# A change to a kernel

A Trainium2 kernel in Tile. Each change is traced through the code before it is run; then its result is given, and at the end why.

## The inputs

From the reference program:

~~~python
D_MODEL = 1024
BATCH = 1
SEQ = 256
DEPTH = 1
RET_WIDTH = D_MODEL
RET_HEADS = 8
RET_HEAD_DIM = RET_WIDTH // RET_HEADS
RET_CHUNK = 128
ROPE_BASE = 10000.0
LRU_WIDTH = D_MODEL
LRU_BLOCKS = 8
LRU_BLOCK_DIM = LRU_WIDTH // LRU_BLOCKS
LRU_C = 8.0
CONV_WIDTH = 4
MIX_WIDTH = RET_WIDTH + LRU_WIDTH
IN_SPLITS = (RET_WIDTH, 2 * RET_WIDTH, 3 * RET_WIDTH, 4 * RET_WIDTH, 4 * RET_WIDTH + LRU_WIDTH)
IN_WIDTH = 4 * RET_WIDTH + 2 * LRU_WIDTH
NORM_EPS = 1e-6
D_MIX = D_MODEL
HEAD_DIM = 64
ATTN_WIDTH = D_MIX // 2
CONV_WIDTH_2 = D_MIX // 4
POOL_WIDTH = D_MIX - ATTN_WIDTH - CONV_WIDTH_2
N_ATTN_HEADS = ATTN_WIDTH // HEAD_DIM
POOL_WINDOWS = (2, 4, 8, 16)
N_POOL_GROUPS = len(POOL_WINDOWS)
POOL_GROUP = POOL_WIDTH // N_POOL_GROUPS
CONV_K = 3
MOBA_BLOCK = 256
MOBA_TOP_K = 3
NUM_BUCKETS = 32
MAX_DISTANCE = 1024
D_FF = ((8 * D_MODEL // 3 + 255) // 256) * 256
IN_COLS = 3 * ATTN_WIDTH + 3 * CONV_WIDTH_2 + POOL_WIDTH
DEEPNORM_ALPHA = (2.0 * DEPTH) ** 0.25
def setup_inputs(seed=0):
    out = dict(first_inputs(seed))
    for name, value in second_inputs(seed + 1).items():
        if name != "x":
            out[name + "_2"] = value
    for name, value in third_inputs(seed + 2).items():
        if name != "x":
            out[name + "_3"] = value
    return out
def setup_inputs(seed=0):
    import zlib
    import numpy as np
    out = dict(_drawn_inputs(seed))
    spreads = {}
    factors = {'conv_b': 3.721,
     'gate_a_b': 8.0,
     'gate_x_b': 8.0,
     'mem_norm_3': 8.0,
     'ffn1_norm_3': 5.315,
     'xattn_norm_3': 8.0,
     'ffn2_norm_3': 5.523,
     'rwkv_w1_3': 8.0,
     'rwkv_w2_3': 8.0,
     'rwkv_a0_3': 6.872,
     'rwkv_k_k_3': 8.0,
     'rwkv_k_a_3': 5.341,
     'rwkv_ln_w_3': 6.423,
     'rwkv_ln_b_3': 8.0,
     'gmlp_v_norm_3': 33.467,
     'gmlp_b_s_3': 5.336}
    for name, (base, spread) in spreads.items():
        noise = np.random.default_rng([zlib.crc32(name.encode()), seed]).standard_normal(out[name].shape)
        drawn = base * np.exp(spread * noise) if base else spread * noise
        out[name] = __import__('jax').numpy.asarray(drawn.astype(out[name].dtype))
    for name, factor in factors.items():
        out[name] = (out[name] * factor).astype(out[name].dtype)
    return out
~~~

## The kernel

This version passes the check below. Parts that the changes do not touch are left out, as marked.

~~~python
import math
from contextlib import ExitStack
import numpy as np
import concourse.bass as bass
import concourse.tile as tile
from concourse import mybir
from concourse._compat import with_exitstack
F32 = mybir.dt.float32
R32 = mybir.dt.float32r
F16 = mybir.dt.float16
I32 = mybir.dt.int32
AF = mybir.ActivationFunctionType
ALU = mybir.AluOpType
AX = mybir.AxisListType
P = 128
T = 256
# ... lines 17 to 62 left out
def _rope():
    inv = 10000.0 ** (-np.arange(0, P, 2, dtype=np.float64) / P)
    ang = np.arange(T, dtype=np.float64)[None, :] * inv[:, None]
# ... lines 66 to 86 left out
def _pool_counts():
    pos = np.arange(1, T + 1, dtype=np.float32)
    rows = [np.repeat((np.float32(1) / np.minimum(pos, np.float32(w)))[None], 64, 0) for w in (2, 4, 8, 16)]
    a = np.concatenate(rows).reshape(2, P, T).transpose(1, 0, 2)
# ... lines 91 to 113 left out
def blocks_of(i):
    w = {}
    a = i["w_in"]
    for n, key in enumerate(("in_q", "in_k", "in_v", "in_gr", "in_x", "in_gl")):
        part = a[:, n * D:(n + 1) * D]
        w[key] = _groups(part) if key == "in_v" else _tiles(part)
# ... lines 120 to 162 left out
def arrays_of(i):
# ... lines 164 to 166 left out
    out["vecs"] = np.ascontiguousarray(np.concatenate([_vec(i[n]) for n, _ in VECS], 1))
# ... lines 168 to 186 left out
class Block:
# ... lines 188 to 195 left out
    def both(self, s):
        h, o = divmod(s.start, WB // 2)
        return self.parts[h][:, :, o:o + s.stop - s.start]
class Pair:
# ... lines 200 to 206 left out
    def hi(self, k, n=None, i=0):
        k, o = divmod(k, 4)
        return self.parts[k][:, o if n is None else slice(o, o + n), i]
# ... lines 210 to 213 left out
class Net:
# ... lines 215 to 236 left out
        self.pre, self.post, self.raws, self.wait = [], [], 2, False
        self.sent, self.clock, self.queue, self.idle = {0: 0.0}, 0.0, 0.0, 1.0
    def nm(self, s):
        self.n += 1
        return f"{s}_{self.n}"
# ... lines 242 to 258 left out
    def psum(self, tag="d", bufs=4, cols=512):
        return self.pp.tile([P, cols], F32, tag=tag, name=self.nm("ps" + tag), bufs=bufs)
# ... lines 261 to 288 left out
        self.later(1, f, post=True)
    def chain(self, *fs):
        for i, f in enumerate(fs):
            self.later(i + 1, f)
    def later(self, n, f, post=False):
        (self.post if post else self.pre).append([n, f])
# ... lines 295 to 309 left out
    def _dma(self, chunks=1):
        key, j = self.plan[self.dma_i]
        t = self.slot([P, WB])
        n = WB // chunks
        for c in range(chunks):
            self.nc.sync.dma_start(t[:, c * n:(c + 1) * n], self.io["w_" + key][j][:, c * n:(c + 1) * n])
# ... lines 316 to 321 left out
    def _split(self):
# ... lines 323 to 327 left out
        s = slice(part * WB // 2, (part + 1) * WB // 2)
# ... lines 329 to 367 left out
    def take(self, key, hold=False, both=True):
        i = self.take_i
        assert self.plan[i][0] == key, (self.plan[i], key)
        if not hold:
            self.done()
        self._need(i, int(both))
# ... lines 374 to 395 left out
    def mul(self, out, w, x, k, first, last, wide=False):
        mm = self.nc.tensor.matmul
        self.clock += 0.43 if len(w) == 1 else 0.3 if wide else 0.32
        self.idle = 0.0
        if len(w) == 1:
            mm(out[:, :T], w[0], x[:, k], start=first, stop=last)
            return
        if wide:
            mm(out, w[0], x.two(k), start=first, stop=False)
        else:
            mm(out[:, :T], w[0], x.hi(k), start=first, stop=False)
            mm(out[:, :T], w[0], x.lo(k), start=False, stop=False)
        mm(out[:, :T], w[1], x.hi(k), start=False, stop=last)
    def mul_tok(self, out, x, k, t, block, s, first, last):
        mm = self.nc.tensor.matmul
# ... lines 411 to 413 left out
        ts = slice(t * P, (t + 1) * P)
        if block.whole is not None:
            mm(out, x[:, k, ts], block[s][0], start=first, stop=last)
            return
        hi, lo = x.hi(k)[:, ts], x.lo(k)[:, ts]
        if wide:
            w = block[s]
            mm(out, hi, w[0], start=first, stop=False)
            mm(out, hi, w[1], start=False, stop=False)
            mm(out, lo, w[0], start=False, stop=last)
        else:
            mm(out, hi, block.both(s), start=first, stop=False)
            mm(out[:, :T], lo, block[s][0], start=False, stop=last)
    def linear(self, key, x, kt, mt, evict, drain=True, late=None, extra=None, before=None, spare=2, wide=False):
        n0 = {8: 4, 16: 2}.get(kt, 0) if late is None else late
        extra = extra or (1 if kt > 8 else 4)
        if n0:
            blocks = [self.take(key, hold=b > 0) for b in range(n0 * kt // 16)]
            ps = [self.psum("xd"[m >= spare]) for m in range(n0)]
            for k in range(kt):
                if before:
                    before(k)
                for m in range(n0):
                    b, j = divmod(m * kt + k, 16)
                    s = slice(j * P, (j + 1) * P)
# ... lines 439 to 447 left out
        for m in range(n0, mt):
            ps = self.psum()
            for k in range(kt):
                j = m * kt + k
                if j % 16 == 0:
                    block = self.take(key, both=False)
                elif j % 16 == 8:
                    self.second()
                s = slice((j % 16) * P, (j % 16 + 1) * P)
# ... lines 457 to 466 left out
            if m < mt - 1:
                for _ in range(n):
# ... lines 469 to 474 left out
            if m == mt - 1:
                for _ in range(n):
# ... lines 477 to 482 left out
    def linear_tok(self, key, x, ng, evict, drain=True, every=2, late=False, extra=False):
        held = []
        for g in range(ng):
            ps = [self.psum() for _ in range(2)]
            for k in range(KD):
                if k % 4 == 0:
                    block = self.take(key, both=False)
                elif k % 4 == 2:
                    self.second()
                s = slice(k % 4 * 512, (k % 4 + 1) * 512)
# ... lines 493 to 522 left out
    def rms_start(self, gname, g0=0, halves=True, final=False, want="rows"):
# ... lines 524 to 549 left out
    def rms_stats(self, st, at=2, short=False):
        if st["want"] != "rows":
# ... lines 552 to 561 left out
            if at:
                self.later(at, cols)
# ... lines 564 to 567 left out
            at += 2
# ... lines 569 to 584 left out
        if at:
            self.later(at, run)
# ... lines 587 to 591 left out
        ps = self.psum("x")
# ... lines 593 to 596 left out
    def setup(self):
# ... lines 598 to 600 left out
        ps = self.psum("x")
        for _ in range(self.WARM):
# ... lines 603 to 607 left out
        key, j = self.plan[0]
        self.raw[0] = self.slot([P, WB])
        tiles = lambda a: a.rearrange("p (m k c) -> p m k c", m=2, k=KD)
        for a, b in self.STEPS:
            nc.sync.dma_start(xf[:, a * T:b * T], io["x0"][:, a * T:b * T])
            nc.sync.dma_start(tiles(self.raw[0])[:, :, a:b], tiles(io["w_" + key][j])[:, :, a:b])
# ... lines 614 to 622 left out
        for _ in range(2):
            self._dma()
        self.ident, self.mean = misc[:, :P], misc[:, P:]
        self.one = self.const([P, 1], tag="one")
        nc.gpsimd.memset(self.one, 1.0)
        self.act(self.one, self.one)
    def block1(self):
# ... lines 630 to 660 left out
        self.hl[0].parts = [self.slot([P, 2, WB // 2], R32) for _ in range(2)]
        for a, b in self.STEPS:
            for k in range(a, b):
                self.split(x[:, k], xp.hi(k), xp.lo(k), self.col("norm_in_g", k))
            for m, t in enumerate(self.hl[0].parts):
                s = slice(a * P, b * P)
# ... lines 667 to 698 left out
        def ev_x(m, ps):
# ... lines 700 to 702 left out
            for j, ps in held:
                nc.vector.tensor_mul(xr[:, j], ps[:, :T], r)
                at = 2 if m > 4 else 1 + j // 2
                self.later(at, lambda j=j: last(j))
                self.later(at + 1, lambda j=j: taps(j))
                self.later(at + 2, lambda j=j: gate(j))
# ... lines 709 to 746 left out
        for n, at in enumerate((7, 9, 11, 14, 16, 19, 21, 23)):
            self.later(at, lambda n=n: scan(n))
# ... lines 749 to 788 left out
        def attend(h, pt):
# ... lines 790 to 794 left out
            at = lambda t: room[1][:, t, h * P:(h + 1) * P]
            def copy():
                for t in range(2):
                    self.act(at(t), po[:, t * P:(t + 1) * P], accum_out=mu[:, 2 * h + t:2 * h + t + 1])
                self.ts(mu[:, 2 * h:2 * h + 2], mu[:, 2 * h:2 * h + 2], -1.0 / P)
            def squares():
                for t in range(2):
                    i = 2 * h + t
                    self.act(self.tmp("t")[:, :P], at(t), AF.Square, bias=mu[:, i:i + 1], accum_out=gv[:, i:i + 1])
# ... lines 804 to 826 left out
        def gate_out(k, ps, other):
# ... lines 828 to 830 left out
            def silu():
                o[0] = other()
                self.act(g, g, AF.Silu)
            def out():
                nc.vector.tensor_mul(g, o[0], g)
                self.split(g, yp.hi(k), yp.lo(k), lazy=True)
# ... lines 837 to 861 left out
    def ln_finish(self, st, gname, bname, nxt=None, units=(2, 2, 2)):
# ... lines 863 to 867 left out
        ps = self.psum("x")
# ... lines 869 to 881 left out
        ps = self.psum("x")
# ... lines 883 to 909 left out
        self.rms_stats(nxt, at=3)
    def mem_start(self):
# ... lines 912 to 916 left out
        def end():
            self.drop(m)
            r = self.rms_stats(st, at=0)
# ... lines 920 to 925 left out
        self.later(8, end, post=True)
        self.mem_dram = self.pd.tile([2, P, WB], F32, name="mem_dram", tag="mem_dram")
        self.fill_n = 0
    def fill(self, n=1):
        out = []
        x = self.mem["xp"]
        for u in range(self.fill_n, self.fill_n + n):
# ... lines 933 to 939 left out
            if u < 8:
                for k in range(KD):
                    s = slice((u % 2 * 8 + k) * P, (u % 2 * 8 + k + 1) * P)
                    self.mul(ps, self.mem_w[s], x, k, k == 0, k == KD - 1, wide=True)
                out.append(lambda u=u, ps=ps: self.merge(self.mem_k[:, u], ps))
            else:
                g, t = divmod(u - 8, 2)
                for k in range(KD):
                    self.mul_tok(ps, x, k, t, self.mem_w, slice(k * 256, (k + 1) * 256), k == 0, k == KD - 1)
# ... lines 949 to 966 left out
    def mem_load(self):
        self.mem_k, self.mem_v = self.slot([P, KD, T]), self.slot([P, 2, D])
        for i, t in enumerate((self.mem_k, self.mem_v)):
# ... lines 970 to 975 left out
        row = self.tmp("e", 512, bufs=4)[:8, :384]
# ... lines 977 to 983 left out
    def block2(self, st):
# ... lines 985 to 1004 left out
        v, at = vat[:, :2], vat[:, 2:]
# ... lines 1006 to 1009 left out
        S = self.tmp("asum", [P, 8, 2], bufs=1)
        mx = self.tmp("amax", [P, 8, 2], bufs=1)
        def soft(h):
            s = slice(64 * (h % 2), 64 * (h % 2) + 64)
# ... lines 1014 to 1017 left out
            parts = ((0, slice(0, P)), (1, slice(P, 384)))
# ... lines 1019 to 1035 left out
        def attend(h, e):
# ... lines 1037 to 1041 left out
            def out():
                for t in range(2):
                    self.act(at[:, t, h * 64:(h + 1) * 64], po[:, t * 64:(t + 1) * 64], scale=S[:, h, t:t + 1])
# ... lines 1045 to 1047 left out
        def turned(m):
            pt = self.psum("x")
            for t in range(2):
                nc.tensor.transpose(pt[:, t * P:(t + 1) * P], at[:, t, m * P:(m + 1) * P], self.ident)
# ... lines 1052 to 1158 left out
    def swiglu(self, st, f, l, nxt):
# ... lines 1160 to 1163 left out
        rows = {}
        def ev(g, t, ps):
            s = rows[g, t] = self.tmp("t")
# ... lines 1167 to 1176 left out
        def turn(g):
# ... lines 1178 to 1182 left out
            for i in range(2):
                for t in range(2):
                    nc.tensor.transpose(pt[:, i * T + t * P:i * T + (t + 1) * P], rows[g, t][:, i * P:(i + 1) * P],
                                        self.ident)
            both = pt.rearrange("p (i t) -> p i t", i=2)
            hi, lo = hp.hi(m, 2), hp.lo(m, 2)
            rest = lambda: nc.vector.tensor_sub(lo, both, hi.bitcast(F32))
            if g < KF // 2 - 1:
                self.soon(lambda: nc.scalar.copy(hi, both))
                self.later(1, rest)
            else:
                nc.scalar.copy(hi, both)
# ... lines 1195 to 1205 left out
    def xattn(self, st, l, nxt):
# ... lines 1207 to 1210 left out
        S = self.tmp("xs", [P, 4, 2], bufs=1)
# ... lines 1212 to 1215 left out
        def soft(h):
# ... lines 1217 to 1227 left out
            def expo():
                for t in range(2):
                    s = slice(t * T, (t + 1) * T)
                    self.act(e[:, s], ps[:, s], AF.Exp, scale=rc16[:, t:t + 1], bias=mx[:, h, t:t + 1],
                             accum_out=S[:, h, t:t + 1])
            def scale():
                nc.vector.reciprocal(S[:, h], S[:, h])
                for t in range(2):
                    s = slice(t * T, (t + 1) * T)
# ... lines 1237 to 1274 left out
    def gmlp(self, st, nxt):
# ... lines 1276 to 1281 left out
        v = [self.slot([P, 2 * D]) for _ in range(2)]
# ... lines 1283 to 1303 left out
        def mix(m, u):
            pv = self.psum("x")
            for c in range(2):
                nc.tensor.matmul(pv[:, c * P:(c + 1) * P], v[c][:, m * P:(m + 1) * P], ws[:, m], start=True, stop=True)
            t = self.tmp("t")
            def out():
                self.stt(t.rearrange("p (c t) -> p c t", c=2), pv[:, :T].rearrange("p (c t) -> p c t", c=2),
                         self.col("gmlp_v_norm_3", m), bs[:, m:m + 1].to_broadcast([P, 2, P]), ALU.mult, ALU.add)
                nc.vector.tensor_mul(t, t, u)
                self.split(t, yp.hi(m), yp.lo(m), lazy=True)
# ... lines 1314 to 1329 left out
    def rwkv(self, st, nxt):
        nc, io, x, r = self.nc, self.io, self.x, st["r"]
        mm, mul, add = nc.tensor.matmul, ALU.mult, ALU.add
# ... lines 1333 to 1344 left out
        wl = [self.slot([P, WB]) for _ in range(3)]
        for t, n in zip(wl, ("lora1", "lora2", "lora3")):
            nc.sync.dma_start(t[:, :io[n].shape[1]], io[n])
        h, dx = self.slot([P, KD, T]), self.slot([P, KD, T])
        parts = lambda key: self.slot([P, KD, T]) if key in self.WHOLE else Pair(self, KD)
# ... lines 1350 to 1373 left out
        def inputs(k):
# ... lines 1375 to 1382 left out
            ts[k] = [self.tmp("t") for _ in range(3)]
            for u, i in zip(ts[k], (1, 4, 5)):
# ... lines 1385 to 1387 left out
        self.keep, self.wait = 2, True
# ... lines 1389 to 1398 left out
        def room():
            BK.extend(self.slot([P, 4, 2, 4, 64]) for _ in range(2))
# ... lines 1401 to 1406 left out
        psl, sums = [], []
# ... lines 1408 to 1410 left out
        def lora(k):
            if k == 0:
                psl.extend(self.psum("x") for _ in range(2))
            for n, (t, w, c) in enumerate(zip(ts.pop(k), (c1[:, k, :64], c1[:, k, 64:], g1[:, k]), (0, 64, P))):
                for s in range(2):
                    mm(psl[s][:, c:c + w.shape[1]], t[:, s * P:(s + 1) * P], w, start=k == n == 0, stop=k == 7,
                       skip_group_check=True)
# ... lines 1418 to 1430 left out
        def turn():
            pt = [self.psum("x") for _ in range(2)]
            for n, (c, w) in enumerate(((0, P), (P, P), (T, 32))):
# ... lines 1434 to 1441 left out
        def total(i, m, t, sl):
            if i == m == 0:
                sums.append(self.psum("x"))
            for s in range(2):
                c = i * 32 + s * 16 + 2 * m
                mm(sums[0][:, c:c + 2], t[:, s * P:(s + 1) * P], sl, start=True, stop=True)
        sqs = []
        def ev_k(m, ps):
            if m % 2 == 0:
                sqs.append(self.tmp("e", 512, bufs=4))
            sq = sqs[-1][:, m % 2 * T:m % 2 * T + T]
            nc.scalar.copy(outer(BK, m), q4(ps[:, :T]))
            self.act(inner(BK, m), q4(ps[:, :T]), scale=self.col("rwkv_k_k_3", m))
            self.act(sq, ps[:, :T], AF.Square, scale=self.col("rwkv_k_k_3", m))
            self.later(1, lambda: total(0, m, sq, sel))
        def norms(f):
            nv, n_, na = (nn[:, i, :, 8 * f:8 * f + 8] for i in range(3))
            self.ts(nv, sums[0][:, :32].rearrange("p (s h) -> p s h", s=2)[:, :, 8 * f:8 * f + 8], 1e-24, None, ALU.max)
            self.rsqrt(n_, nv, na)
            self.later(1, lambda: turn_norms(f))
        def turn_norms(f):
            ps = self.psum("x")
            for s in range(2):
                nc.tensor.transpose(ps[:8, s * P:(s + 1) * P], nn[:, 1, s, 8 * f:8 * f + 8], self.ident)
            self.soon(lambda: nc.scalar.copy(nt[:8, f], ps[:8, :T]))
        self.later(5, lambda: norms(0), post=True)
        self.later(9, lambda: norms(1), post=True)
        def lora2(m):
            ps, pa = self.psum("x"), self.psum("x")
            s = slice(1024 + m * P, 1024 + (m + 1) * P)
            mm(ps[:, :T], wl[0][:64, s], tw[:64, 0], start=True, stop=True)
            mm(pa[:, :T], wl[0][64:, s], tw[64:, 0], start=True, stop=True)
            ring = late[0]
            L, ta, ka = self.tmp("t"), ring[:, m % 3], ring[:, 3 + m % 5]
            kr, beta = outer(BK, m), inner(BK, m)
            ip = pe = None
            p4 = lambda i: pe[:, :, i:i + 64].rearrange("p (c e) s -> p c e s", e=2)
            def acts():
                self.act(L, ps[:, :T], AF.Tanh, scale=0.5, bias=w0h[:, m:m + 1])
                self.act(ta, pa[:, :T], AF.Tanh, scale=0.5, bias=a0h[:, m:m + 1])
                self.act(ka, ta, scale=kah[:, m:m + 1], bias=kb[:, m:m + 1])
                self.act(L, L, bias=self.one)
            def scan():
                nc.vector.tensor_tensor_scan(L, reset, L, 0.0, op0=mul, op1=add)
                nc.vector.tensor_mul(q4(ka), kr, q4(ka))
            def exps():
                nonlocal ip, pe
                ip, pe = self.tmp("t"), self.tmp("e", 512, bufs=4)[:, :260].rearrange("p (c s) -> p c s", c=4)
                nb = self.psum("x")
                mm(nb[:, :T], heads[:, m % 4], nt[:, m // 4], start=True, stop=True)
                self.soon(lambda: nc.vector.tensor_mul(beta, beta, q4(nb[:, :T])))
                nc.gpsimd.memset(pe[:, :, 0:1], 1.0)
                self.act(ip, L, AF.Exp, scale=NDEC / 2)
                self.act(pe[:, :, 1:], L.rearrange("p (c s) -> p c s", c=4), AF.Exp, scale=-NDEC / 2)
            def inverses():
                nc.vector.tensor_mul(kr, q4(ka), q4(ip))
                self.stt(ip, ta, 1.0, ip, add, mul)
            def scaled():
                nc.vector.tensor_mul(inner(AR, m), beta, p4(0))
                self.stt(beta, q4(ip), 0.5, beta, mul, mul)
                nc.gpsimd.tensor_copy(pend[:, m], pe[:, :, 64])
            def with_r():
                rho = outer(AR, m)
                nc.vector.tensor_mul(q4(ka), rho, q4(ka))
                nc.vector.tensor_mul(rho, rho, p4(1))
                self.later(1, lambda: total(1, m, ka, selr[:, m]))
                if m < 6:
                    self.later(1, lambda: self.mid.append(lambda: gram(m)))
                else:
                    self.later(1, lambda: gram(m))
            self.soon(acts)
            self.chain(scan, exps, inverses, scaled)
            late_r[m] = with_r
        def gates(m):
            ps = self.psum("x")
            for i in range(2):
                s, o = slice((m + i) * P, (m + i + 1) * P), ps[:, i * T:(i + 1) * T]
                mm(o, wl[1][:, s], tw[:, 1], start=True, stop=False)
                mm(o, wl[1][:, 1024 + (m + i) * P:1024 + (m + i + 1) * P], tw[:, 2], start=False, stop=True)
            nc.scalar.copy(flat(g[:, m:m + 2]), ps)
        G, BT = [], []
        Gh = lambda hd: G[hd // 4][:, hd % 4]
        def gram(m):
            if m % 2 == 0:
# ... lines 1526 to 1536 stand in the diff
            if m % 2:
                send(m // 2)
            if m == 7:
                fetch()
        def by_tokens(m):
            if m % 4 == 0:
                BT.append(self.slot([P, 4, 4, P]))
            bk = BK[m // 4][:, m % 4].rearrange("p c (e q) s -> p (c e) (q s)", e=2)
            t = self.tmp("e", 512, bufs=4)
            nc.vector.tensor_mul(t.rearrange("p (c s) -> p c s", c=4), bk, pend[:, m, :, None].to_broadcast([P, 4, P]))
            def turn():
                pt = self.psum("x")
                for c in range(4):
                    nc.tensor.transpose(pt[:, c * P:(c + 1) * P], t[:, c * P:(c + 1) * P], self.ident)
                nc.scalar.copy(flat(BT[m // 4][:, m % 4]), pt)
                if m % 4 == 3:
                    self.drop(BK[m // 4])
            self.later(1, turn)
        blk = [slice(32 * i, 32 * i + 32) for i in range(4)]
        copies = [nc.scalar.copy, nc.vector.tensor_copy]
        dram = [self.pd.tile([P, 32, 32], F32, name=n, tag=n) for n in ("low_dram", "inv_dram")]
        sq = lambda a: a.rearrange("p (s t) -> p s t", s=32)
        def send(i):
            gq = G[i].rearrange("p h (c e) t -> p h c e t", e=2)
            for n, s in enumerate(blk):
                o = 32 * n + 8 * i
                nc.sync.dma_start(dram[0][o:o + 8].rearrange("q s t -> s q t"), gq[s, :, :, 1 - n // 2, s])
        def fetch():
            uy.append(self.slot([P, WB]))
            nc.sync.dma_start(sq(uy[0][:, :1024]), dram[0])
            y = uy[0][:, 1024:]
            nc.gpsimd.memset(y, 0.0)
            nc.gpsimd.memset(y[:, ::33], 1.0)
        def column(s):
            u, y = sq(uy[0][:, :1024]), sq(uy[0][:, 1024:])
            j, t = s + 1, 31 - s
            w = self.tmp("t")[:, :j * t].rearrange("p (j t) -> p j t", j=j)
            nc.vector.tensor_mul(w, u[:, s:j, j:].to_broadcast([P, j, t]), y[:, :j, s:j].to_broadcast([P, j, t]))
            nc.vector.tensor_sub(y[:, :j, j:], y[:, :j, j:], w)
        def gather():
            inv.append(self.slot([P, 32, 64]))
            nc.gpsimd.memset(flat(inv[0]), 0.0)
            nc.sync.dma_start(dram[1], sq(uy[0][:, 1024:]))
            for n in (0, 2, 1, 3):
                s = blk[n]
                nc.sync.dma_start(inv[0][s, :, blk[n % 2]], dram[1][s].rearrange("q j t -> j q t"))
        uy, inv = [], []
        def beside(i):
            X = sq(uy[0][:, :1024])
            ps = {}
            at = lambda p: slice(p * 32, (p + 1) * 32)
            def across():
                ps[0] = self.psum("x")
                for p in range(8):
                    hd, cp = divmod(8 * i + p, 2)
                    for n, c in ((0, 2 * cp + 1), (2, 2 * cp)):
                        mm(ps[0][blk[n + 1], at(p)], Gh(hd)[blk[n], c, blk[n + 1]], X[blk[n], 8 * i + p],
                           start=True, stop=True)
                for n in (0, 2):
                    copies[n // 2](flat(X[blk[n + 1], 8 * i:8 * i + 8]), ps[0][blk[n + 1], :T])
            def corner():
                ps[0] = self.psum("x")
                for p in range(8):
                    for n in (0, 2):
                        mm(ps[0][blk[n], at(p)], X[blk[n + 1], 8 * i + p], inv[0][blk[n + 1], 8 * i + p, blk[1]],
                           start=True, stop=True)
                for n in (0, 2):
                    self.ts(inv[0][blk[n], 8 * i:8 * i + 8, blk[1]], ps[0][blk[n], :T].rearrange("p (a c) -> p a c", c=32), -1.0)
            return across, corner
        def zipped(steps, n):
            def run():
                for f in steps[:n]:
                    f()
                del steps[:n]
                if steps:
                    self.later(1, run)
            self.later(1, run)
        AR, late, late_r = [], [], {}
        def room_r():
            xr.append(parts("rw_r"))
            late.append(self.slot([P, KD, T]))
            self.keep = 1
        self.later(5, room_r)
        for k in range(KD):
            self.later(5 + k // 3, lambda k=k: mixed(0, k, xr[0]))
        for m in range(8):
            self.later(m + 5, lambda m=m: lora2(m))
        self.linear("rw_k", xk, KD, 8, ev_k, drain=False, late=4, before=before)
        self.done()
        self.drop(xk)
        AR.extend(self.slot([P, 4, 2, 4, 64]) for _ in range(2))
        xv = dx if "rw_v" in self.WHOLE else parts("rw_v")
        for k in range(KD):
            self.later(1 + k // 2, lambda k=k: mixed(3, k, xv))
        def mixes_end():
            self.drop(h, *[] if xv is dx else [dx])
            self.keep = 3
        self.later(4, mixes_end)
        self.later(5, lambda: self.drop(wl[0]))
        self.keep, self.raws = 1, 1
        def ev_r(m, ps):
            nc.scalar.copy(outer(AR, m), q4(ps[:, :T]))
            self.soon(late_r[m])
        self.linear("rw_r", xr[0], KD, 8, ev_r, drain=False, late=0)
# ... lines 1641 to 1649 stand in the diff
        def ev_v(gr, t, ps):
            for e in range(2):
                s = slice(64 * e, 64 * e + 64)
                nc.scalar.copy(SV[t][s, e, gr * 512:(gr + 1) * 512], ps[s])
        self.keep, self.raws, self.limit = 0, 2, self.take_i + 4
        self.linear_tok("rw_v", xv, 2, ev_v, drain=False, every=1)
        self.done()
        self.drop(xv)
        nc.vector.tensor_copy(nn[:, 3], sums[0][:, 32:64].rearrange("p (s h) -> p s h", s=2))
        bonus = nn[:, 3]
        self.drain()
        self.drop(cst)
        work = self.slot([P, WB])
        Rs = work[:, :1024].rearrange("p (f m i) -> p f m i", f=2, m=8)
        ST = work[:, 1024:1536].rearrange("p (m i) -> p m i", m=8)
        SD = work[:, 1536:].rearrange("p (m i) -> p m i", m=8)
        yt = self.slot([P, 2, D])
        bst = self.tmp("bst2", [P, 16, 6], bufs=1)
        bag = self.tmp("bag2", [P, 32, 2], bufs=1)
        gn = self.tmp("gn", [P, 3, 32], bufs=1)
        m4 = lambda a: a.rearrange("p (m i) -> p m i", m=4)
        rows = [(slice(64 * e, 64 * e + 64), slice(64 - 64 * e, P - 64 * e)) for e in (0, 1, 0, 1)]
        svf = lambda c: SV[c // 2][:, c % 2].rearrange("p (m f i) -> p m f i", m=8, f=2)
# ... lines 1673 to 1730 stand in the diff
            s = slice(16 * t, 16 * t + 16)
            def stats(i):
                for hd in range(4 * i, 4 * i + 4):
                    nc.vector.bn_stats(bst[:, hd], y[:, hd])
                for hd in range(4 * i, 4 * i + 4):
                    nc.vector.bn_aggr(bag[:, t * 16 + hd], bst[:, hd])
            def factor():
                self.ts(gn[:, 0, s], bag[:, s, 1], 64e-5, None, add)
                self.rsqrt(gn[:, 1, s], gn[:, 0, s], gn[:, 2, s])
            def apply(q):
                hs, s = slice(8 * q, 8 * q + 8), slice(t * 16 + 8 * q, t * 16 + 8 * q + 8)
                nc.vector.tensor_sub(y[:, hs], y[:, hs], bag[:, s, 0:1].to_broadcast([P, 8, 64]))
                nc.vector.tensor_mul(y[:, hs], y[:, hs], gn[:, 1, s, None].to_broadcast([P, 8, 64]))
            return [lambda i=i: stats(i) for i in range(4)] + [factor] + [lambda q=q: apply(q) for q in range(2)]
        def bonuses(q, t):
            for e in range(2):
                p, hs = slice(64 * e, 64 * e + 64), slice(8 * q, 8 * q + 8)
                sv = SV[t][p, e].rearrange("p (h i) -> p h i", h=16)[:, hs]
                nc.vector.tensor_mul(bv[p, t].rearrange("p (h i) -> p h i", h=16)[:, hs], sv,
                                     bonus[p, t, hs, None].to_broadcast([64, 8, 64]))
        def gated(m, t):
            pt, o = self.psum("x"), slice(t * P, (t + 1) * P)
            for n, src in enumerate((yt, bv)):
                nc.tensor.transpose(pt[:, n * P:(n + 1) * P], src[:, t, m * P:(m + 1) * P], self.ident)
            def out():
                self.act(yo[:, m, o], pt[:, :P], scale=self.col("rwkv_ln_w_3", m), bias=self.col("rwkv_ln_b_3", m))
                nc.vector.tensor_add(yo[:, m, o], yo[:, m, o], pt[:, P:T])
                nc.vector.tensor_mul(yo[:, m, o], yo[:, m, o], g[:, m, o])
# ... lines 1759 to 1765 stand in the diff
        self.drop(*wl[1:])
        for i in range(0, 32, 8):
            for n in (0, 2):
                nc.vector.transpose(uy[0][blk[n], 32 * i:32 * i + 256], inv[0][blk[n], i:i + 8, blk[0]])
        steps = [beside(i) for i in range(4)]
        for n in range(2):
            for st in steps:
                st[n]()
        self.drop(*uy)
        bv, yo = self.slot([P, 2, D]), self.slot([P, KD, T])
        self.limit = None
        for q in range(2):
# ... lines 1778 to 1789 stand in the diff
                        self.tock()
                        self.pump()
        blocks = []
        steps = normal(1)
        def half(m, t):
            ps, o = self.psum(), slice(t * P, (t + 1) * P)
            for k in range(KD):
                j = m % 2 * KD + k
                mm(ps[:, :P], blocks[m // 2][j * P:(j + 1) * P][0], yo[:, k, o], start=k == 0, stop=k == KD - 1)
            def evict():
                nc.vector.tensor_add(x[:, m, o], ps[:, :P], x[:, m, o])
                if t:
                    self.rms_feed(nx, m, x[:, m])
            self.later(1 + 2 * (1 - t), evict)
        nx = None
        for m in range(8):
            self.tick()
            if m % 2 == 0:
                blocks.append(self.take("rw_o", hold=True))
            half(m, 0)
            self.pump()
            for f in steps[m:m + 1 + (m == 5)] if m < 6 else []:
                f()
            if m in (5, 6):
                for i in range(4):
                    gated(4 * (m - 5) + i, 1)
                    self.tock()
            if m == 6:
                self.drop(work, *inv, *SV, *G, *BT, *AR)
                nx = nxt()
        for m in range(8):
            self.tick()
            half(m, 1)
            self.tock()
            if m % 2:
                self.drop(*self.cur.pop(0).parts)
            self.pump()
        self.drain()
        self.drop(yt, bv, g, yo)
        self.mem_load()
        self.rms_stats(nx)
        return nx
    def final(self, st):
        self.drain()
        for k, n in ((0, 1), (1, 1), (2, 2), (4, 2), (6, 2)):
            xg = st["xg"][:, k:k + n]
            self.nc.vector.tensor_mul(xg, xg, st["r"][:, None].to_broadcast([P, n, T]))
            self.nc.sync.dma_start(self.io["out"][:, k * T:(k + n) * T], xg.rearrange("p k t -> p (k t)"))
    def store(self):
        self.nc.sync.dma_start(self.io["out"], self.x.rearrange("p k t -> p (k t)"))
def program(tc, io, plan, dev=None):
    with ExitStack() as ctx:
        net = Net(ctx, tc, io, plan)
        ctx.enter_context(tc.manual_schedule())
        net.setup()
        def begin(*a, **kw):
            st = net.rms_start(*a, **kw)
            for k in range(KD):
                net.rms_feed(st, k, net.x[:, k], lazy=False)
            net.rms_stats(st)
            return st
        start = lambda *a, **kw: lambda: net.rms_start(*a, **kw)
        if dev == "b1":
            st = net.block1()
            net.drain()
            for k in range(KD):
                net.stt(net.x[:, k], net.x[:, k], net.col("norm_out_g", k), st["r"], ALU.mult, ALU.mult)
            net.store()
        elif dev == "b12":
            net.block2(net.block1())
            net.store()
        elif dev == "ffn":
            st = net.swiglu(begin("ffn1_norm_3"), "ffn1", 0, start("mix_norm_3", halves=False))
            net.store()
        elif dev == "rwkv":
            net.mem_start()
            net.drain()
            for _ in range(12):
                net.fill()[0]()
            net.mem_keys_end()
# ... lines 1870 to 1872 left out
        elif dev == "xat":
            net.mem_start()
            net.drain()
            for _ in range(16):
# ... lines 1877 to 1886 left out
        else:
            st = net.block2(net.block1())
            for l in range(2):
                st = net.swiglu(st, "ffn1", l, start("mix_norm_3", 8 * l, halves=l == 1, want="both" if l else "rows"))
# ... lines 1891 to 1908 left out
~~~

## The check

Each version is built for the chip and then run in the instruction-level simulator with its race detector on. The run must end, and the outputs must be finite and agree with the reference within bounds. A version can fail by a data race, a semaphore race, a deadlock, NaN or inf, wrong values, a read of memory that it has not written, or a refusal by the build. The simulator fills memory that was never written with NaN and refuses most reads of bytes that still belong to an earlier tile. Tile gives a tile its slot at its first write; tiles of one tag take their slots in the order in which the code first writes them, while other ready work may be reordered; a deadlock over slots is found when the kernel is built.

## Change 1, to the kernel above

~~~diff
--- before.py
+++ after.py
@@ -1526,11 +1526,12 @@
                 G.append(self.slot([P, 4, 4, P]))
                 self.keep = max(self.keep - 1, 0)
             ar, bk = (b[m // 4][:, m % 4].rearrange("p c (e q) s -> p (c e) (q s)", e=2) for b in (AR, BK))
-            for hd in range(2):
-                ps = self.psum("xd"[m < 5])
-                s = slice(64 * hd, 64 * hd + 64)
-                for c in range(4):
+            ps2 = [self.psum("xd"[m < 5]) for _ in range(2)]
+            for c in range(4):
+                for hd, ps in enumerate(ps2):
+                    s = slice(64 * hd, 64 * hd + 64)
                     mm(ps[:, c * P:(c + 1) * P], bk[s, c], ar[s, c], start=True, stop=True)
+            for hd, ps in enumerate(ps2):
                 nc.vector.tensor_mul(Gh(2 * m + hd).rearrange("p (a e) c -> p a e c", e=2),
                                      ps.rearrange("p (a e c) -> p a e c", a=2, e=2),
                                      gmask[:, None].to_broadcast([P, 2, 2, P]))
@@ -1641,9 +1642,6 @@
         self.drop(*xr)
         SV = [self.slot([P, 2, D]) for _ in range(2)]
         self.later(2, lambda: self.drop(*late))
-        for t in range(2):
-            for e in range(2):
-                nc.gpsimd.memset(SV[t][64 - 64 * e:P - 64 * e, e], 0.0)
         for m in range(8):
             self.later(2 + m // 4, lambda m=m: by_tokens(m))
         self.later(3, lambda: zipped([lambda s=s: column(s) for s in range(31)] + [gather], 4))
@@ -1673,58 +1671,57 @@
         key = [slice(64 * f, 64 * f + 64) for f in range(2)]
         def chain(q):
             ms, mq = range(4 * q, 4 * q + 4), slice(4 * q, 4 * q + 4)
-            R, Y = [None, None], [None, None]
-            at = lambda m: slice((m - 4 * q) * 64, (m - 4 * q + 1) * 64)
-            def state(out, c, k, first):
-                for m in ms:
-                    for f in range(2):
-                        mm(out[f][:, at(m)], AR[q][key[f], m % 4, c // 2, k], ST[key[f], m], start=first and m == ms[0],
-                           stop=True, skip_group_check=True)
+            banks = [self.psum("d") for _ in range(2)]
+            R = lambda c: banks[c % 2][rows[c][1]].rearrange("p (f m i) -> p f m i", f=2, m=4)
+            Y = lambda c: banks[c % 2][rows[c][0]].rearrange("p (f m i) -> p f m i", f=2, m=4)
+            pairs = [(m, f) for m in ms for f in range(2)]
+            first = lambda m, f: (m, f) == (ms[0], 0)
+            def state(out, c, k, fresh):
+                for m, f in pairs:
+                    mm(out[:, f, m - ms[0]], AR[q][key[f], m % 4, c // 2, k], ST[key[f], m],
+                       start=fresh and first(m, f), stop=True, skip_group_check=True)
             def direct(c):
-                a0 = 64 - 64 * (c % 2)
-                for f in range(2):
-                    ps = self.psum("d")
-                    R[f], Y[f] = ps[:, :T], ps[:, T:]
-                    for m in ms:
-                        mm(R[f][rows[c][1], at(m)], Gh(2 * m + f)[:, c, a0:a0 + 64], svf(c)[:, m, f],
-                           start=m == ms[0], stop=c == 0, skip_group_check=True)
+                pv, a0 = rows[c][0], 64 - 64 * (c % 2)
+                return [lambda m=m, f=f: mm(R(c)[:, f, m - ms[0]], Gh(2 * m + f)[pv, c, a0:a0 + 64], svf(c)[pv, m, f],
+                                            start=first(m, f), stop=c == 0, skip_group_check=True) for m, f in pairs]
             def right(c):
                 pb = rows[c][1]
                 if c:
-                    state([t[pb] for t in R], c, 2 * (c % 2) + 1 - c % 2, False)
+                    state(R(c), c, 2 * (c % 2) + 1 - c % 2, False)
                 for f in range(2):
-                    copies[f](Rs[pb, f, mq], m4(R[f][pb]))
+                    copies[f](Rs[pb, f, mq], R(c)[:, f])
             def solve(c):
                 e = c % 2
                 pv, pb = rows[c]
                 ps = self.psum("x")
-                for f in range(2):
-                    for m in ms:
-                        o = f * T + (m - 4 * q) * 64
-                        mm(ps[pb, o:o + 64], inv[0][pb, 4 * m + 2 * f + c // 2], Rs[pb, f, m], start=True, stop=True)
+                other = direct(c + 2) if c < 2 else []
+                for i, (m, f) in enumerate(pairs):
+                    o = f * T + (m - ms[0]) * 64
+                    mm(ps[pb, o:o + 64], inv[0][pb, 4 * m + 2 * f + c // 2], Rs[pb, f, m], start=True, stop=True)
+                    for g in other[i:i + 1]:
+                        g()
                 self.act(svf(c)[pb, mq, 0], m4(ps[pb, :T]), scale=-1.0)
                 self.ts(svf(c)[pb, mq, 1], m4(ps[pb, T:]), -1.0)
                 if c:
-                    state([t[pv] for t in Y], c, 2 * e + e, True)
+                    state(Y(c), c, 2 * e + e, True)
             def step(c):
                 if c < 3:
                     ps = self.psum("x")
-                    for m in ms:
-                        for f in range(2):
-                            mm(ps[key[f], at(m)], BT[q][:, m % 4, c, key[f]], svf(c)[:, m, f], start=True, stop=True)
+                    for m, f in pairs:
+                        o = (m - ms[0]) * 64
+                        mm(ps[key[f], o:o + 64], BT[q][:, m % 4, c, key[f]], svf(c)[:, m, f], start=True, stop=True)
                     if c:
                         nc.vector.tensor_mul(SD[:, mq], ST[:, mq], pend[:, mq, c:c + 1].to_broadcast([P, 4, 64]))
                         nc.vector.tensor_add(ST[:, mq], SD[:, mq], m4(ps[:, :T]))
                     else:
                         nc.vector.tensor_copy(ST[:, mq], m4(ps[:, :T]))
                 r0 = 64 * (c % 2)
-                for f in range(2):
-                    for m in ms:
-                        mm(Y[f][rows[c][0], at(m)], Gh(2 * m + f)[:, c, r0:r0 + 64], svf(c)[:, m, f],
-                           start=c == 0 and m == ms[0], stop=True, skip_group_check=True)
+                for m, f in pairs:
+                    mm(Y(c)[:, f, m - ms[0]], Gh(2 * m + f)[:, c, r0:r0 + 64], svf(c)[:, m, f],
+                       start=c == 0 and first(m, f), stop=True, skip_group_check=True)
                 y4 = yt[:, c // 2].rearrange("p (m f i) -> p m f i", m=8, f=2)
                 for f in range(2):
-                    copies[f](y4[rows[c][0], mq, f], m4(Y[f][rows[c][0]]))
+                    copies[f](y4[rows[c][0], mq, f], Y(c)[:, f])
             return direct, right, solve, step
         def normal(t):
             y = yt[:, t].rearrange("p (h i) -> p h i", h=16)
@@ -1759,7 +1756,9 @@
             self.soon(out)
         chains = [chain(q) for q in range(2)]
         for direct, _, _, _ in chains:
-            direct(0)
+            for both in zip(direct(0), direct(1)):
+                for f in both:
+                    f()
         g = self.slot([P, KD, T])
         for m in range(0, 8, 2):
             gates(m)
@@ -1778,12 +1777,12 @@
             for t in range(2):
                 self.later(2 + 4 * q + 2 * t, lambda q=q, t=t: bonuses(q, t))
         for i, f in enumerate(normal(0)):
-            self.later(15 + i, f)
+            self.later(13 + i // 2, f)
         for m in range(8):
-            self.later(22 + m, lambda m=m: gated(m, 0))
+            self.later(17 + m, lambda m=m: gated(m, 0))
         for c in range(4):
             for f in range(4):
-                if f or c:
+                if f:
                     for ch in chains:
                         self.tick()
                         ch[f](c)
~~~

### Trace

1. The hunks in order.
- `gram`: both heads' PSUM tiles are taken first as `ps2`; the matmuls interleave `hd` inside `c`; the masked multiplies follow.
- The `SV` memsets are removed: `SV[t][64:128, 0]` and `SV[t][0:64, 1]` are no longer zeroed.
- `chain`: two "d" tiles `banks` per chain replace two per chunk. `R(c)` and `Y(c)` are partition halves of `banks[c % 2]`, with `f` in the columns. `direct` returns closures and contracts over `pv` only. `solve(c)` issues `direct(c + 2)` for c < 2.
- `direct(0)` and `direct(1)` are issued together before the loop.
- `normal(0)` moves to `13 + i // 2`, `gated(m, 0)` to `17 + m`, and the loop skips f = 0 for every c.

2. `gram`. Two tiles of a tag with `bufs=4` are live together. hd = 0 contracts rows 0:64 into `ps2[0]`, hd = 1 rows 64:128 into `ps2[1]`. The two row tiles write different tiles and so different banks. Each matmul is `start=True, stop=True` on columns `c*128`. A start clears bits and keeps data, so earlier columns survive to the multiply.

3. Partitions, from `rows`. For c = 0, 2: pv = 0:64, pb = 64:128. For c = 1, 3: pv = 64:128, pb = 0:64. So `banks[0]` holds Y on 0:64 and R on 64:128, and `banks[1]` holds the reverse. Each half is `(f m i)` = 2·4·64 = 512 fp32, one bank row. f = 0 owns columns 0:256 and f = 1 owns 256:512.

4. Does anything read `SV` unwritten? `ev_v` writes `SV[t][s, e]` with s = 64e:64e+64, which is pv of chunk c = 2t + e.
- `direct` now reads `svf(c)[pv, m, f]`, which `ev_v` wrote.
- `step(c)` reads all of `svf(c)[:, m, f]`. Its pb half is written in `solve(c)` by `self.act(svf(c)[pb, mq, 0], ...)` and `self.ts(svf(c)[pb, mq, 1], ...)`, and f = 2 precedes f = 3 in the loop.
- `bonuses` reads `SV[t][p, e]` with p = 64e:64e+64, again pv.
The zeros had made the pb rows of the old contraction contribute nothing, so dropping those rows gives the same sum. The memsets were GpSimd writes that ordered later accesses to those halves.

5. Written-bits. `direct(0)`'s first matmul starts `banks[0]` on quadrants 2 and 3, clearing the whole bank row there; the other seven overwrite disjoint columns. `direct(1)` does the same in `banks[1]` on quadrants 0 and 1. `right(1)` accumulates with `fresh` False onto set bits. `state(Y(c), ..., True)` starts only on the Y quadrants, so R's bits stay. `solve(0)` restarts R in `banks[0]` for c = 2, after `right(0)` read `R(0)`; Tile orders that write after the read. `Y(2)` restarts after `step(0)` copied `Y(0)`. The arithmetic holds.

6. Slots. Two chains times two banks is 4 "d" tiles, equal to `bufs=4`, all first written in the `zip` loop. `gates`, `solve`, `step` and `gated` use "x". The next "d" request is `self.psum()` in `half`, after the chain loop, so the four can be released by then.

7. Row tiles in `direct` and `solve`. In the `zip` loop rows 0:64 go to `banks[0]` and rows 64:128 to `banks[1]`. In `solve(0)` the `inv` matmuls use rows 64:128 into the "x" tile while `direct(2)` uses rows 0:64 into `banks[0]`. The banks differ in both places.

8. Row tiles in `state`. Can two row tiles write one bank and quadrant together? The line is `mm(out[:, f, m - ms[0]], AR[q][key[f], ...], ST[key[f], m], ...)`, with `key[0]` = 0:64 and `key[1]` = 64:128.
- Before the change `out[f]` came from `ps = self.psum("d")` per f, so each row tile had its own bank.
- Now `pairs` for q = 0 runs (0,0), (0,1), (1,0) … (3,1). In `right(1)`, `out = R(1)` is `banks[1]`, partitions 0:64.
- (0,0) contracts rows 0:64 into columns 0:64. (0,1) contracts rows 64:128 into columns 256:320. Both land in `banks[1]`, quadrants 0 and 1.
- (1,0) and (1,1) repeat this at columns 64 and 320, and (3,0) and (3,1) at 192 and 448.
What lies between the neighbours? They are consecutive TensorE instructions. Neither reads what the other writes, and `ST` is ready for both after `step(0)`. Tile gives two TensorE instructions queue order only. The Trainium skill, "TensorE: Matmul & The Clock Gate", states that matmuls start and end in program order, and that matmuls in distinct row groups run concurrently, a few ns apart. The Trainium skill, "PSUM — Partial Sum Buffer", states that different row tiles cannot access one bank at once, that software must synchronise them, and that disjoint columns do not separate collisions; error 1004 was measured at four or more columns. These outputs are 64 columns wide. No printed line puts a wait between (m,0) and (m,1). The name `skip_group_check=True` points to accumulation grouping, and it adds no ordering. This is a PSUM bank conflict, first in `right(1)` of chain 0, then in `state(Y(c), ...)` and every c from 1 to 3.

9. The copies. `copies[0]` is ScalarE and `copies[1]` VectorE. In `right(0)` they read `R(0)[:, 0]` and `R(0)[:, 1]`, now one bank and the same quadrants. Tile serialises same-bank pairs of two engines within a tensor, so this costs time only. `solve` has that pattern on `ps[pb, :T]` and `ps[pb, T:]` under the same rule.

10. Delays. The loop makes one tick per chain call. It had 15 stages × 2 = 30 calls and now has 12 × 2 = 24. `step(1)` writes `yt[64:128, 0]` at calls 11 and 12, where it was 13 and 14. `normal(0)` has 7 pieces at 13, 13, 14, 14, 15, 15, 16, all after call 12: four `stats`, `factor` at 15, `apply(0)` at 15, `apply(1)` at 16. `gated(0, 0)` at 17 follows them, and `gated(7, 0)` at 24 meets the last call. The bodies of `tick`, `tock` and `pump` are left out, so the exact count is not confirmed. `bonuses` at 2 to 8 precede `gated`, which reads `bv`.

11. Weighing. The removed memsets close on `[pv]` and on the writes in `solve`. Written-bits and slot counts close, and the delays fit one tick per call. The fault left is step 8: two row tiles back to back into one bank and quadrant pair, issued that way on every schedule. A delay error from step 10 is only possible and comes no earlier than call 13, after `right(1)` at call 7. The forecast is a PSUM bank conflict reported as a data race.

Verdict before the run: it fails with a data race (chance of passing: 22 in 100).

### Result

The version failed with a data race.

~~~text
PsumBankConflict: PSUM bank conflict (core 0): PE WRITE(psd_1129_8673) and the earlier PE WRITE(psd_1129_8673) both use PSUM bank 7, partitions 0-31, and nothing orders them: the earlier instruction is PE instruction #5376 and engine PE is only synchronized with PE instructions through #5351. PSUM collision: two Tensor Engine matmuls from different row tiles (stationary operands at SBUF partitions 0 and 64, tiling mode 64x64) write the same PSUM bank quadrant (partitions 0-63 and 0-63) without ordering. The PE array runs different row tiles of one tiling mode concurrently; on trn2 this is NRT error 1004 (PSUM_COLLISION) at 4 or more fp32 columns per matmul and silently wrong sums at 1-2 columns.
Prior Instruction I-8989 :  PE Matmult wait:S[DVE_49]>=1330 out=[dt.float32@psd_1129_8673_set:[[512, 64], [1, 64]]] in=[dt.float32@s6_1123_8667_set+1024:[[2048, 64], [1, 64]], dt.float32@s8_998_7919_set+128:[[2048, 64], [1, 64]]] start_tensor_calc=False stop_tensor_calc=True tile_size=(64, 64) tile_position=(0, 0) 
Current Instruction I-8990 :  PE Matmult out=[dt.float32@psd_1129_8673_set+256:[[512, 64], [1, 64]]] in=[dt.float32@s6_1123_8667_set+132096:[[2048, 64], [1, 64]], dt.float32@s8_998_7919_set+131200:[[2048, 64], [1, 64]]] start_tensor_calc=False stop_tensor_calc=True tile_size=(64, 64) tile_position=(64, 0) 
~~~

## Trying a fix

Step 8 found it. I-8989 (stationary partition 0, columns from 0) and I-8990 (stationary partition 64, output `+256`) are the `(0,0)` and `(0,1)` matmuls of `state(R(1), ...)` in psd_1129_8673, bank 7, partitions 0-63. Nothing orders #5376 before its successor. The same slip is in `state(Y(c), ...)`.

~~~diff
--- before.py
+++ after.py
@@ -1673,16 +1673,17 @@
             ms, mq = range(4 * q, 4 * q + 4), slice(4 * q, 4 * q + 4)
             banks = [self.psum("d") for _ in range(2)]
-            R = lambda c: banks[c % 2][rows[c][1]].rearrange("p (f m i) -> p f m i", f=2, m=4)
-            Y = lambda c: banks[c % 2][rows[c][0]].rearrange("p (f m i) -> p f m i", f=2, m=4)
+            view = lambda c, p: [m4(b[p, c % 2 * T:(c % 2 + 1) * T]) for b in banks]
+            R = lambda c: view(c, rows[c][1])
+            Y = lambda c: view(c, rows[c][0])
             pairs = [(m, f) for m in ms for f in range(2)]
-            first = lambda m, f: (m, f) == (ms[0], 0)
+            first = lambda m: m == ms[0]
             def state(out, c, k, fresh):
                 for m, f in pairs:
-                    mm(out[:, f, m - ms[0]], AR[q][key[f], m % 4, c // 2, k], ST[key[f], m],
-                       start=fresh and first(m, f), stop=True, skip_group_check=True)
+                    mm(out[f][:, m - ms[0]], AR[q][key[f], m % 4, c // 2, k], ST[key[f], m],
+                       start=fresh and first(m), stop=True, skip_group_check=True)
             def direct(c):
                 pv, a0 = rows[c][0], 64 - 64 * (c % 2)
-                return [lambda m=m, f=f: mm(R(c)[:, f, m - ms[0]], Gh(2 * m + f)[pv, c, a0:a0 + 64], svf(c)[pv, m, f],
-                                            start=first(m, f), stop=c == 0, skip_group_check=True) for m, f in pairs]
+                return [lambda m=m, f=f: mm(R(c)[f][:, m - ms[0]], Gh(2 * m + f)[pv, c, a0:a0 + 64], svf(c)[pv, m, f],
+                                            start=first(m), stop=c == 0, skip_group_check=True) for m, f in pairs]
             def right(c):
                 pb = rows[c][1]
@@ -1690,5 +1691,5 @@
                     state(R(c), c, 2 * (c % 2) + 1 - c % 2, False)
                 for f in range(2):
-                    copies[f](Rs[pb, f, mq], R(c)[:, f])
+                    copies[f](Rs[pb, f, mq], R(c)[f])
             def solve(c):
                 e = c % 2
@@ -1704,5 +1705,5 @@
                 self.ts(svf(c)[pb, mq, 1], m4(ps[pb, T:]), -1.0)
                 if c:
-                    state(Y(c), c, 2 * e + e, True)
+                    state(Y(c), c, 2 * e + e, c == 3)
             def step(c):
                 if c < 3:
@@ -1718,9 +1719,9 @@
                 r0 = 64 * (c % 2)
                 for m, f in pairs:
-                    mm(Y(c)[:, f, m - ms[0]], Gh(2 * m + f)[:, c, r0:r0 + 64], svf(c)[:, m, f],
-                       start=c == 0 and first(m, f), stop=True, skip_group_check=True)
+                    mm(Y(c)[f][:, m - ms[0]], Gh(2 * m + f)[:, c, r0:r0 + 64], svf(c)[:, m, f],
+                       start=False, stop=True, skip_group_check=True)
                 y4 = yt[:, c // 2].rearrange("p (m f i) -> p m f i", m=8, f=2)
                 for f in range(2):
-                    copies[f](y4[rows[c][0], mq, f], Y(c)[:, f])
+                    copies[f](y4[rows[c][0], mq, f], Y(c)[f])
             return direct, right, solve, step
         def normal(t):
~~~

Each `f` gets its own bank, and the parity of `c` picks the column half, so `state` never mixes row tiles in one bank and still needs four "d" tiles. The risk is the written bits: `R` and `Y` now share quadrants. `direct(1)`, `direct(2)` and `direct(3)` clear them for `Y(0)`, `Y(1)` and `Y(2)`; only `Y(3)` restarts, after `R(2)` is copied. Row-tile changes in `direct` precede waits through `ST`. Hidden delay faults remain possible, but a pass is likelier. Chance of passing: 80 in 100.

The patched version passed the check.

The run confirms that the two row tiles of `state` no longer meet in one bank quadrant and that the outputs agree, though the patched version was not run on a chip. It cures the fault and keeps four "d" tiles, the early `direct(c + 2)` and the removed memsets. It gives up the own start of `Y(0)`, `Y(1)` and `Y(2)`, which now rely on bits cleared by `direct`. The new column layout was not tested alone.

## Why change 1 failed

The deciding rule is in the message and in the Trainium skill, "PSUM — Partial Sum Buffer": different row tiles of one tiling mode may not write one bank quadrant unordered. Before the change, `state` wrote to `out[f]`, a separate `self.psum("d")` tile per `f`, so each row tile had its own bank. A chip would be harmed: the skill page reports error 1004 at four or more fp32 columns, and these outputs have 64.

The trace in hindsight. Step 8 decided it. Step 10 rested on the left-out `tick`, `tock` and `pump`, and said so. The patched version keeps the delays `13 + i // 2` and `17 + m`, the removed memsets, the `[pv]` contraction and the interleaved `gram`, so those doubts are settled in the simulator only. The account of written-bits in step 5 belongs to the old layout; in the patched version only `direct` and `Y(3)` start a region. The trace named no second certain fault, and the run showed none.

To carry over. When a change packs several matmul outputs into one PSUM tile, list the start partitions of the stationary operands of neighbouring matmuls. Two different row tiles of one tiling mode writing the same bank and quadrant need separate tiles, other quadrants or an ordering, and disjoint columns do not separate them.
